# A change to a kernel

A Trainium2 kernel in Tile for eight cores. Each change is traced through the code before it is run; then its result is given, and at the end why.

## The inputs

From the reference program:

~~~python
D_MODEL = 2048
BATCH = 1
SEQ = 256
DEPTH = 2
N_META = 16
EPS = 1e-6
NEG = -1e30
ATT_BLOCK = 128
SWA_HEADS = 16
SWA_KV_HEADS = 4
SWA_HEAD_DIM = 64
SWA_WINDOW = 128
MLA_HEADS = 16
MLA_Q_RANK = 512
MLA_KV_RANK = 256
MLA_NOPE_DIM = 64
MLA_ROPE_DIM = 32
MLA_V_DIM = 64
ROPE_THETA = 10000.0
REC_EXPAND = 128
REC_HEADS = D_MODEL // REC_EXPAND
REC_VDIM = D_MODEL // REC_HEADS
REC_CHUNK = 64
D_FF = 5632
CONV_WIDTH = 3
N_ATT_LAYERS = (DEPTH + 1) // 2
N_REC_LAYERS = DEPTH // 2
SWA_Q = SWA_HEADS * SWA_HEAD_DIM
SWA_KV = SWA_KV_HEADS * SWA_HEAD_DIM
ATT_IN = SWA_Q + 2 * SWA_KV + MLA_Q_RANK + MLA_KV_RANK + MLA_ROPE_DIM
ATT_OUT = SWA_Q + MLA_HEADS * MLA_V_DIM
REC_K = REC_HEADS * REC_EXPAND
REC_V = REC_HEADS * REC_VDIM
REC_IN = 2 * REC_K + 2 * REC_V
kernel_name = 'hybrid_swa_mla_hgrn2_convffn_meta'
_drawn_inputs = setup_float32
def setup_float32(seed: int = 0) -> dict:
    key = jax.random.key(0)
    ks = jax.random.split(key, 24)
    f32 = jnp.float32
    def w(k, shape, fan_in):
        return jax.random.normal(k, shape, f32) * (fan_in ** -0.5)
    def gain(k, shape):
        return 1.0 + 0.02 * jax.random.normal(k, shape, f32)
    NA, NR = N_ATT_LAYERS, N_REC_LAYERS
    return {
        'x': jax.random.normal(ks[0], (BATCH, SEQ, D_MODEL), f32),
        'meta_tokens': jax.random.normal(ks[1], (N_META, D_MODEL), f32),
        'mix_norm': gain(ks[2], (DEPTH, D_MODEL)),
        'ffn_norm': gain(ks[3], (DEPTH, D_MODEL)),
        'final_norm': gain(ks[4], (D_MODEL,)),
        'att_w_in': w(ks[5], (NA, D_MODEL, ATT_IN), D_MODEL),
        'att_sinks': 0.5 * jax.random.normal(ks[6], (NA, SWA_HEADS), f32),
        'mla_q_norm': gain(ks[7], (NA, MLA_Q_RANK)),
        'mla_w_uq': w(ks[8], (NA, MLA_Q_RANK, MLA_HEADS * (MLA_NOPE_DIM + MLA_ROPE_DIM)), MLA_Q_RANK),
        'mla_kv_norm': gain(ks[9], (NA, MLA_KV_RANK)),
        'mla_w_ukv': w(ks[10], (NA, MLA_KV_RANK, MLA_HEADS * (MLA_NOPE_DIM + MLA_V_DIM)), MLA_KV_RANK),
        'att_w_out': w(ks[11], (NA, ATT_OUT, D_MODEL), ATT_OUT),
        'rec_w_in': w(ks[12], (NR, D_MODEL, REC_IN), D_MODEL),
        'rec_lower_bounds': jax.random.normal(ks[13], (NR, REC_K), f32),
        'rec_out_norm': gain(ks[14], (NR, REC_VDIM)),
        'rec_w_out': w(ks[15], (NR, REC_V, D_MODEL), REC_V),
        'ffn_w_up': w(ks[16], (DEPTH, D_MODEL, D_FF), D_MODEL),
        'ffn_w_gate': w(ks[17], (DEPTH, D_MODEL, D_FF), D_MODEL),
        'ffn_conv_w': w(ks[18], (DEPTH, CONV_WIDTH, D_FF), CONV_WIDTH),
        'ffn_conv_b': 0.01 * jax.random.normal(ks[19], (DEPTH, D_FF), f32),
        'ffn_w_down': w(ks[20], (DEPTH, D_FF, D_MODEL), D_FF),
    }
def setup_float32(seed=0):
    import zlib
    import numpy as np
    out = dict(_drawn_inputs(seed))
    spreads = {}
    factors = {'mix_norm': 3.524,
     'final_norm': 8.204,
     'att_sinks': 64.0,
     'mla_q_norm': 8.0,
     'mla_kv_norm': 8.0,
     'rec_out_norm': 18.172,
     'ffn_conv_b': 39.971,
     'ffn_norm': 8.0}
    for name, (base, spread) in spreads.items():
        noise = np.random.default_rng([zlib.crc32(name.encode()), seed]).standard_normal(out[name].shape)
        drawn = base * np.exp(spread * noise) if base else spread * noise
        out[name] = jnp.asarray(drawn.astype(out[name].dtype))
    for name, factor in factors.items():
        out[name] = (out[name] * factor).astype(out[name].dtype)
    return out
def setup_inputs():
    return {k: jnp.asarray(v).astype(jnp.bfloat16) for k, v in setup_float32(0).items()}
~~~

## The kernel

This version passes the check below. Parts that the changes do not touch are left out, as marked.

~~~python
import numpy as np
import ml_dtypes
import concourse.bass as bass
from concourse import mybir
A = mybir.AluOpType
F = mybir.ActivationFunctionType
X = mybir.AxisListType.X
BF, F16, F32, I32 = mybir.dt.bfloat16, mybir.dt.float16, mybir.dt.float32, mybir.dt.int32
CORES = ("core_a", "core_b", "hbm")
EPS = 1e-6
D = 2048
HALVES = ((0, 144, ((0, 72), (72, 72))), (144, 128, ((144, 128),)))
KT = ((0, 72), (72, 72), (144, 128))
YS = 16.0
AS = 64.0
WARM = 44
EBUFS = 9
# ... lines 18 to 39 left out
def _consts16():
# ... lines 41 to 52 left out
    for nm, m in (("swa", swa), ("mla", mla)):
# ... lines 54 to 60 left out
    lv = [s == t]
# ... lines 62 to 83 left out
def kernel(tc, ins, outs):
    nc = tc.nc
    V, S, P, T = nc.vector, nc.scalar, nc.gpsimd, nc.tensor
# ... lines 87 to 90 left out
    pp = persist.__enter__()
# ... lines 92 to 97 left out
    pz = tc.sbuf_pool(name="s1p", bufs=1)
    pz_ = pz
    pz = pz.__enter__()
    def mm():
        return pm.tile([128, 512], F32, name="mm", tag="mm")
    def tp(dt=F32):
        return pt.tile([128, 512 if dt == F32 else 1024], dt, name="tp", tag="tp")
    wdmas = []
# ... lines 106 to 112 stand in the diff
                mybir.DependencyInfo(mybir.DependencyClass.Sync, mybir.DependencyReason.DATA),
                reason="keep the DMA queues shallow for the exchanges",
            )
        wdmas.append(d)
        return d
    def queue_after(ins, other):
        tc.add_manual_dep(
            ins.ins, other.ins.name,
# ... lines 121 to 127 stand in the diff
    rot, selm = _consts32()
    dA, dB = nc.inline_tensor(a16, name="c16a"), nc.inline_tensor(b16, name="c16b")
    dR, dS = nc.inline_tensor(rot, name="crot"), nc.inline_tensor(selm, name="csel")
    dbf = nc.inline_tensor(np.eye(128).astype(ml_dtypes.bfloat16), name="cbf")
    xA = pz.tile([72, 2, 256], BF, name="xA")
# ... lines 133 to 140 stand in the diff
    sel = pe.tile([24, 256], F32, name="sel")
    lraw = pe.tile([128, 1], BF, name="lraw")
    sraw = pe.tile([128, 2], BF, name="sraw")
    wuq_raw = pe.tile([128, 4, 192], BF, name="wuq_raw")
    wukv = pe.tile([128, 2, 256], BF, name="wukv")
    cwraw = pe.tile([8, 704], BF, name="cwraw")
    oraw = pp.tile([128, 1], BF, name="oraw")
    la = nc.scalar.dma_start
# ... lines 149 to 173 stand in the diff
    C16 = {n: t16a[:, o:o + w] for n, (o, w) in oa.items()} | {n: t16b[:, o:o + w] for n, (o, w) in ob.items()}
    id16 = C16["ident"]
    onesb = pp.tile([128, 128], BF, name="onesb")
    warm = pz.tile([128, 128], BF, name="warm")
    P.memset(warm[:], 0.0)
    wps = mm()
    for _ in range(WARM):
# ... lines 181 to 189 left out
    eps1, epsy, clamp, eps2, lnsc = (cst[:, k:k + 1] for k in range(5))
    gains = pp.tile([128, 2, 5], F32, name="gains")
    gsc = pp.tile([128, 2, 5], F32, name="gsc")
    gps = tp(BF)
    for c in range(2):
        T.transpose(gps[:, 8 * c:8 * c + 5], graw[:, 128 * c:128 * c + 128], identb[0:5, 0:5])
        V.tensor_copy(gains[:, c, :], gps[:, 8 * c:8 * c + 5])
    V.tensor_scalar(gsc[:], gains[:], 1.0 / YS, None, A.mult)
    lgain = pe.tile([128, 1], F32, name="lgain")
    sink = pe.tile([128, 2], F32, name="sink")
# ... lines 200 to 206 stand in the diff
        V.tensor_copy(lgain[0:96, :], lraw[0:96, :])
        V.tensor_copy(sink[:], sraw[:])
        V.tensor_scalar(nsink[:], sraw[:], -1.0, None, A.mult)
    def mla_weights():
        for h in range(2):
            P.tensor_copy(wuq[:, :, h, 0:96], wuq_raw[:, :, 96 * h:96 * h + 96])
            P.tensor_copy(wuq[:, :, h, 96:112], wuq_raw[:, :, 96 * h + 80:96 * h + 96])
            P.tensor_copy(wuq[:, :, h, 112:128], wuq_raw[:, :, 96 * h + 64:96 * h + 80])
            P.tensor_copy(wukk[:, :, 64 * h:64 * h + 64], wukv[:, :, 128 * h:128 * h + 64])
    def late_consts():
        V.tensor_copy(ogain[:], oraw[:])
        ps = tp(BF)
        for j in range(6):
            m = 128 if j < 5 else 64
            T.transpose(ps[0:m, 8 * j:8 * j + 8], cwraw[:, 128 * j:128 * j + m], identb[0:8, 0:8])
        V.tensor_copy(cw[:, 0:5, :], ps[:, 0:40].rearrange("p (j r) -> p j r", j=5))
        V.tensor_copy(cw[0:64, 5, :], ps[0:64, 40:48])
    N = [h[1] for h in HALVES]
# ... lines 225 to 230 left out
    ssg = [[lssg[i][0:8, :]] + [sh(pp, [8, N[i]], F32, f"ssg{i}_{k}") for k in range(1, 5)] for i in range(2)]
    hg = [sh(pp, [128, 8, 2, N[i]], F16, f"hg{i}") for i in range(2)]
    og = [[sh(pp, [128, 8, N[i]], F16, f"og{i}_{k}") for k in range(2)] for i in range(2)]
    actg = [[sh(pp, [128, 8 if j < 5 else 4, N[i]], F16, f"act{i}_{j}") for j in range(6)] for i in range(2)]
    zd = [[sh(pe, [128, 8, N[i]], F16, f"zd{i}_{k}") for k in range(3)] for i in range(2)]
    latg = [sh(pe, [128, 6, N[i]], F16, f"latg{i}") for i in range(2)]
    hs = [pp.tile([128, 2, N[i]], F32, name=f"hs{i}") for i in range(2)]
    NSEM = 62
    with tc.collective(replica_groups=G, shared_outs=[t[:] for t in shared], sems=NSEM) as cc:
        nsem = [0]
        def send(dst, src, acq, **how):
            sem = cc.sems[nsem[0]]
            nsem[0] += 1
            inc = cc.remote_dma_broadcast_einops(dst, src, remote_sem=sem, **how)
            cc.wait_inc(sem, inc, acquire=[acq[:]])
# ... lines 246 to 248 left out
        def rows_to_rstd(i, g8, scale, eps, name, lo=0):
            n = N[i] - lo
            ps = tp()
            T.matmul(ps[:, 0:n], ones32[:], g8[:, lo:], start=True, stop=True)
            r = pp.tile([128, n], F32, name=name, tag=f"rstd{i}", bufs=2)
            rms(r[:], ps[:, 0:n], scale, eps)
            return r
# ... lines 256 to 262 left out
        def send_ss(pool, i, sq, k, lo=0):
            n = N[i] - lo
            ps = tp()
            for c in range(2):
                T.matmul(ps[0:1, 0:n], onesb[:, 0:1], sq[:, c, :], start=c == 0, stop=c == 1)
            row = pool.tile([1, n], F32, name="ssrow", tag=f"ssrow{i}", bufs=2)
            V.tensor_copy(row[:], ps[0:1, 0:n])
            send(ssg[i][k][:, lo:], row[:], ssg[i][k], repeat="R p t -> S (R p) t")
        s1st = {}
        def s1a(i):
            t0, n, tiles = HALVES[i]
            ps = tp(BF)
            pv = ps[:, 0:2 * n].rearrange("p (c t) -> p c t", c=2)
            for c in range(2):
                for k, (q0, qn) in enumerate(tiles):
                    src = xA[:, k, 128 * c:128 * c + 128] if i == 0 else xB[:, 128 * c:128 * c + 128]
# ... lines 279 to 283 left out
            sq = pz.tile([128, 2, n], BF, name=f"sq1{i}")
            S.activation(sq[:], pv, F.Square)
            s1st[i] = h1, sq
        def s1b(i):
            t0, n, tiles = HALVES[i]
            h1, sq = s1st[i]
            zq = pz.tile([128, 8, n], F16, name=f"zq{i}")
            zkv = pz.tile([128, 8, n], F16, name=f"zkv{i}")
            zl = pz.tile([128, 6, n], F16, name=f"zl{i}")
            zr = pz.tile([128, n], F16, name=f"zr{i}")
            def group(lts, evict):
                ps = mm()
                for k, lt in enumerate(lts):
                    for c in range(2):
                        T.matmul(ps[:, k * n:k * n + n], lt(c), h1[:, c, :], start=c == 0, stop=c == 1)
                evict(ps[:, 0:len(lts) * n].rearrange("p (k t) -> p k t", t=n))
            def lat(a):
                o, w = (512, 4) if a < 4 else (1024, 2)
                return lambda c: w1[c][:, o + a % 4:o + 128 * w:w]
            group([lat(a) for a in range(0, 3)], lambda p: V.tensor_copy(zl[:, 0:3, :], p))
            group([lat(a) for a in range(3, 6)], lambda p: S.copy(zl[:, 3:6, :], p))
            ps = tp()
            for c in range(2):
# ... lines 307 to 316 stand in the diff
                def ev(p, j0=j0):
                    for s2 in range(2):
                        dst = zkv[:].rearrange("p (j s) t -> p j s t", s=2)[:, j0:j0 + 2, s2, :]
                        (S.copy if s2 else V.tensor_copy)(dst, p)
                group([lambda c, j=j: wkv[c][:, 128 * j:128 * j + 128] for j in range(j0, j0 + 2)], ev)
            send(zd[i][1][:], zkv[:], zd[i][1][:], rearrange="R p S t -> S p R t")
            send(zd[i][2][96:128], zr[96:128, :], zd[i][2][96:128], repeat="R p t -> S p R t")
            yield
            for g, (a, b) in enumerate(((0, 3), (3, 6), (6, 8))):
                group([lambda c, k=k: w1q[c][:, 128 * k:128 * k + 128] for k in range(a, b)],
                      lambda p, a=a, b=b, g=g: lastev.append((S.copy if g % 2 else V.tensor_copy)(zq[:, a:b, :], p)))
            send(zd[i][0][:], zq[:], zd[i][0][:], rearrange="R p S t -> S p R t")
            yield
        def residual(i, pss, scale, gi, ssk, lo=0):
# ... lines 331 to 339 left out
            sq = pp.tile([128, 2, n], BF, name="sq", tag=f"sq{i}")
# ... lines 341 to 345 left out
        def ship(i, y, lo=0):
            send(hview(i, lo).rearrange("p r c t -> p r (c t)"), y[:].rearrange("p c t -> p (c t)"), hg[i][:],
                 repeat="R p f -> S p R f")
        def proj(i, w, srcs, gi, ssk, lo=0):
            n = N[i] - lo
            pss = [mm(), mm()]
            for z0 in (0, 8):
# ... lines 353 to 377 stand in the diff
            for j in range(5):
                for k in range(2):
                    wload(wdn[l][j][:, 4 * k:4 * k + 4, :], dv[4 * k:4 * k + 4, 128 * j:128 * j + 128, :].rearrange("r p n -> p r n"))
            dl = dv[:, 640:704, :].rearrange("r (a p) n -> a r p n", a=4)
            for a in range(4):
                ld(out=wdn[l][5][:, a, :], in_=dl[a])
        abuf = [pp.tile([128, 274], F16, name=f"abuf{j}") for j in range(6)]
        for j in range(6):
            P.memset(abuf[j][:, 0:2], 0.0)
        def ffn_up(l, i, ssk):
            lo = 14 if l == 1 and i == 0 else 0
            t0, nl = HALVES[i][0] + lo, N[i] - lo
# ... lines 390 to 399 stand in the diff
                        T.matmul(dst, wf(k), hv[:, k // 2, k % 2, la:], start=k == 0, stop=k == 15)
                if j < 5:
                    def col(s_):
                        if j < 2:
                            return lambda k: wa[l][k // 8][:, k % 8, s_, 128 * j:128 * j + 128]
                        o = 512 * s_ + 128 * (j - 2)
                        return lambda k: wb[l][k // 4][:, k % 4, o:o + 128]
                    gate, up = ps[:, 0:nl], ps[:, 256:256 + n]
                    run(gate, col(1))
                    run(up, col(0), la)
                else:
                    run(ps[:, 0:nl], lambda k: wb[l][k // 4][:, k % 4, 384:512])
                    gate, up = ps[64:128, 0:nl], ps[0:64, la:nl]
                if j == 0:
                    r16 = rows_to_rstd(i, ssg[i][ssk], 1.0 / (D * YS * YS), epsy, f"r16_{l}{i}", lo)
                rg = r16[0:m, :] if j < 5 else r16[64:128, :]
# ... lines 416 to 452 stand in the diff
        V.memset(lsel[0:64, 0:1], 1.0)
        V.memset(lsel[64:96, 1:2], 1.0)
        everything = {mybir.EngineType.PE, mybir.EngineType.Activation, mybir.EngineType.DVE, mybir.EngineType.Pool}
        order = tc.manual_schedule(engines=everything)
        order.__enter__()
# ... lines 458 to 462 left out
        km = [pe.tile([128, 272], F16, name=f"km{h}") for h in range(2)]
        def redsum(dst, src, rows, lhsT):
            for r in range(8):
# ... lines 466 to 473 stand in the diff
            lsq = pe.tile([128, n], BF, name=f"lsq{i}")
            cg = pe.tile([128, n], F16, name=f"cg{i}")
# ... lines 476 to 481 stand in the diff
            V.tensor_tensor(kvT[:, t0:t0 + n], pskv[:, 0:n], rstd[:], A.mult)
            yield
            ps = tp()
            T.matmul(ps[0:2, 0:n], lsel[0:96, :], lsq[0:96, :], start=True, stop=True)
            row = pe.tile([2, n], F32, name=f"lrow{i}")
            V.tensor_copy(row[:], ps[0:2, 0:n])
            send(lssg[i][8:24, :], row[:], lssg[i][8:24, :], repeat="R p t -> S (R p) t")
# ... lines 489 to 515 left out
        def attend(i, nm, lhs, rhs, vals, sinks, o):
            t0, n, tiles = HALVES[i]
            nk = t0 + n
            qn = tiles[0][1]
# ... lines 520 to 524 left out
            nm_ = pe.tile([128, 4], F32, name="nm" + u)
            for a in range(2):
                ps = mm()
                if i == 0:
                    pv = ps[0:72, 0:288].rearrange("p (h k) -> p h k", h=2)
                    ent = [(a, h, pv[:, h, :], C16["big"][0:72, 0:72], mask[0:72, 144 * a:144 * a + 144]) for h in range(2)]
                    red, dst = pv, nm_[0:72, 2 * a:2 * a + 2]
                else:
                    ent = [(0, a, ps[:, 0:272], C16["big"], mask)]
                    red, dst = ps[:, 0:272], nm_[:, a:a + 1]
# ... lines 535 to 545 left out
            Pt = pt_.tile([128, 2 * 2 * 144], F16, name="P" + u)
# ... lines 547 to 588 left out
        def s3_swa(i):
            yield from attend(i, "swa",
                   lambda h, q0, qn: qs[i][h][:, q0:q0 + qn],
                   lambda h, nk: kvT[0:64, 0:nk],
                   lambda h, kt, kn: vs[0:kn, kt, :], True, osb[i][0])
            send(og[i][0][:], osb[i][0][:], og[i][0][:], repeat="R p t -> S p R t")
            yield
        def s3_lat(i):
# ... lines 597 to 602 stand in the diff
            ln = pe.tile([128, 2, n], F32, name=f"ln{i}")
            S.activation(ln[:], ps[:, 0:2 * n].rearrange("p (s t) -> p s t", s=2), F.Ln, bias=eps2)
            fq = pe.tile([128, n], F32, name=f"fq{i}")
            rk = pe.tile([128, n], F32, name=f"rk{i}")
            S.activation(fq[:], ln[:, 0, :], F.Exp, scale=-0.5, bias=lnsc)
            S.activation(rk[:], ln[:, 1, :], F.Exp, scale=-0.5)
            V.tensor_tensor(fq[64:128, :], fq[64:128, :], rott[64:128, t0:t0 + n], A.mult)
            ps = tp()
            for k, (q0, _) in enumerate(tiles):
# ... lines 612 to 631 stand in the diff
                V.tensor_tensor(km[h][0:64, t0:t0 + n], pk[64 * h:64 * h + 64, 0:n], rk[64 * h:64 * h + 64, :], A.mult)
            for k in range(c):
                S.mul(vm[0:qn, 2 * i + k, :], pk[0:qn, 256 + 128 * k:384 + 128 * k], y[0:qn, k:k + 1])
            yield
        def s3_mla(i):
            yield from attend(i, "mla",
                   lambda h, q0, qn: qm[i][h][:, q0:q0 + qn],
                   lambda h, nk: km[h][:, 0:nk],
                   lambda h, kt, kn: vm[0:kn, kt, 64 * h:64 * h + 64], False, osb[i][1])
            send(og[i][1][:], osb[i][1][:], og[i][1][:], repeat="R p t -> S p R t")
            yield
        gens = {f"{nm}{i}": f(i) for nm, f in (("S", s2), ("W", s3_swa), ("L", s3_lat), ("M", s3_mla)) for i in range(2)}
        def att_proj(i):
            return proj(i, wout, [(k, og[i][k // 8][:, k % 8, :]) for k in range(16)], 2, 1)
# ... lines 646 to 691 stand in the diff
        pr = recp.__enter__()
        ffn_load_down(0)
        wri = [pr.tile([128, 16, 256], BF, name=f"wri{s_}") for s_ in range(4)]
        rw = ins["rec_w_in"][0].rearrange("(c p) (s n) -> s p c n", p=128, s=4)
# ... lines 696 to 709 stand in the diff
        k16 = [pr.tile([128, 2, N[i]], F16, name=f"k16_{i}") for i in range(2)]
        bs = [pr.tile([128, 2, N[i]], F32, name=f"bs{i}") for i in range(2)]
        iT = [pr.tile([128, 2, N[i]], F16, name=f"iT{i}") for i in range(2)]
        sgg = [pr.tile([128, 2, N[i]], F16, name=f"sgg{i}") for i in range(2)]
        am = [pr.tile([128, 2, 128], F16, name=f"am{i}") for i in range(2)]
        for i in range(2):
            P.memset(am[i][:], 0.0)
        kA = pr.tile([128, 2, 144], F16, name="kA")
        vr = pr.tile([128, 2, 3, 128], F16, name="vr")
        lev = C16["lev"].rearrange("p (l o t) -> p l o t", l=6, o=1)
        def rec_in(i, ssk):
            n = N[i]
            for s_ in (1, 0, 2, 3):
                ps = mm()
                for h in range(2):
                    for k in range(16):
                        T.matmul(ps[:, h * n:h * n + n], wri[s_][:, k, 128 * h:128 * h + 128], hg[i][:, k // 2, k % 2, :],
                                 start=k == 0, stop=k == 15)
# ... lines 728 to 757 stand in the diff
            b0 = 16 if i == 0 else 0
            b = bs[i]
            LV = (1, 2, 4, 8, 16, 32, 64)
# ... lines 761 to 764 left out
            def etile():
                return pr.tile([128, 2, n], F16, name="E", tag="E", bufs=EBUFS), pr.tile([128, 2, n], F32, name="D", tag="D", bufs=2)
# ... lines 767 to 785 left out
            lv = tp()[:, 0:384].rearrange("p (l h t) -> p l h t", l=6, h=2)
            l0 = tp()[0:16, 0:160].rearrange("p (l h t) -> p l h t", l=5, h=2) if i == 0 else None
            A_ = am[i]
# ... lines 789 to 795 left out
            diag(0, q16[i], k16[i])
            for li, hh in enumerate(LV):
                (x1, x2, _), (k1, _, _), (_, q2, _) = halves(Es[li], hh), halves(k16[i], hh), halves(q16[i], hh)
                V.tensor_tensor(x1, x1, k1, A.mult)
                V.tensor_tensor(x2, x2, q2, A.mult)
                if hh <= 16:
                    diag(li + 1, Es[li], Es[li])
# ... lines 803 to 823 stand in the diff
                for h in range(2):
                    for s0 in range(0, 128, 2 * hh):
                        T.matmul(ps[s0:s0 + hh, o + hh * h:o + hh * h + hh], Es[li][:, h, b0 + s0:b0 + s0 + hh],
                                 Es[li][:, h, b0 + s0 + hh:b0 + s0 + 2 * hh], start=True, stop=True)
                for s0 in range(0, 128, 2 * hh):
                    S.copy(A_[s0:s0 + hh, :, s0 + hh:s0 + 2 * hh], ps[s0:s0 + hh, o:o + 2 * hh].rearrange("p (h t) -> p h t", h=2))
            ps = mm()
            cm = []
            cross = [(Ec, 0, 16, 16, 0)] if i == 0 else [(kA, 0, 16, 0, 0), (kA, 16, 128, 0, 1)]
            for z, (kx, s0, sn, q0, vi) in enumerate(cross):
                for h in range(2):
                    T.matmul(ps[0:sn, 256 * z + 128 * h:256 * z + 128 * h + 128], kx[:, h, s0:s0 + sn], Ec[:, h, q0:q0 + 128], start=True, stop=True)
                a = pr.tile([128, 2, 128], F16, name="ac_", tag=f"ac_{i}{z}")
                S.copy(a[0:sn], ps[0:sn, 256 * z:256 * z + 256].rearrange("p (h t) -> p h t", h=2))
                cm.append((vi, sn, a))
            if i == 0:
                Dt = pr.tile([128, 2, n], F32, name="D", tag="D", bufs=2)
                P.tensor_tensor(Dt[:], b[:, :, 143:144].broadcast_to([128, 2, n]), b[:], A.subtract)
# ... lines 842 to 847 stand in the diff
                    T.matmul(po[:, h * n:h * n + 16], vr[0:16, h, 0, :], am0[:, h, :], start=True, stop=True)
                dst = po[:, h * n + b0:h * n + b0 + 128]
                for z, (vi, sn, a) in enumerate(cm):
                    T.matmul(dst, vr[0:sn, h, vi, :], a[0:sn, h, :], start=z == 0, stop=False)
                T.matmul(dst, vr[:, h, 2 * i + (1 if i == 0 else 0), :], A_[:, h, :], start=False, stop=True)
# ... lines 853 to 855 left out
            sq = pr.tile([128, 2, w], BF, name="osq", tag=f"osq{i}")
# ... lines 857 to 862 left out
            V.scalar_tensor_tensor(gr[:], gr[:], ogain[:], sgg[i][:, :, lo:], A.mult, A.mult)
            oo = pr.tile([128, 2, w], F16, name="oo", tag=f"oo{i}")
            for h in range(2):
                V.tensor_tensor(oo[:, h, :], pov[:, h, :], gr[:, h, :], A.mult)
                send(og[i][h][:, :, 0:w], oo[:, h, :], og[i][h][:], repeat="R p t -> S p R t")
            yield
# ... lines 869 to 895 stand in the diff
            for c in range(2):
                T.transpose(ps[:, 128 * c:128 * c + 128], y[:, c, :], id16)
            ot = pr.tile([128, 256], F16, name=f"ot{i}")
            V.tensor_copy(ot[:], ps[:, 0:256])
            gv = hg[i][:].rearrange("p r c t -> p (r c t)")[:, 0:2048].rearrange("p (r f) -> p r f", r=8)
            send(gv, ot[:], hg[i][:], repeat="R p f -> S p R f")
            yield
            ps = tp()
            T.matmul(ps[:, 0:1], ssg[i][4][:, lo:], ones32[:, 0:1], start=True, stop=True)
            rc = pr.tile([128, 1], F32, name=f"rc{i}")
            rms(rc[:], ps[:, 0:1], 1.0 / (D * YS * YS), epsy)
            ob_ = wri[1][:, 8 * i:8 * i + 8, :]
            for k in range(2):
                r_ = slice(4 * k, 4 * k + 4)
                if k:
                    S.mul(ob_[:, r_, :], gv[:, r_, :], rc[:])
                else:
                    V.tensor_scalar(ob_[:, r_, :], gv[:, r_, :], rc[:], None, A.mult)
# ... lines 914 to 928 stand in the diff
    recp.__exit__(None, None, None)
    for p in (pstp, psmm, persist):
        p.__exit__(None, None, None)
~~~

## The check

Each version is built for the chip and then run in the instruction-level simulator with its race detector on. The run must end, and the outputs must be finite and agree with the reference within bounds. A version can fail by a data race, a semaphore race, a deadlock, NaN or inf, wrong values, a read of memory that it has not written, or a refusal by the build. The simulator fills memory that was never written with NaN and refuses most reads of bytes that still belong to an earlier tile. Tile gives a tile its slot at its first write; tiles of one tag take their slots in the order in which the code first writes them, while other ready work may be reordered; a deadlock over slots is found when the kernel is built.

## Change 1, to the kernel above

~~~diff
--- before.py
+++ after.py
@@ -106,7 +106,7 @@
     ld = nc.sync.dma_start
     def wload(dst, src, depth=3, after=None):
         d = ld(out=dst, in_=src)
-        dep = after if after is not None else wdmas[-depth].ins if len(wdmas) >= depth else None
+        dep = after.ins if after is not None else wdmas[-depth].ins if len(wdmas) >= depth else None
         if dep is not None:
             tc.add_manual_dep(
                 d.ins, dep.name,
@@ -121,7 +121,6 @@
             mybir.DependencyInfo(mybir.DependencyClass.NoSync, mybir.DependencyReason.DATA),
             reason="its data comes late",
         )
-    S.preload_act_table_set("natural_log_exp_and_others")
     pk16a, pk16b = _consts16()
     a16, oa = _pack(pk16a, np.float16)
     b16, ob = _pack(pk16b, np.float16)
@@ -133,8 +132,10 @@
     xB = pz.tile([128, 256], BF, name="xB")
     identb = pp.tile([128, 128], BF, name="identb")
     graw = pz.tile([5, 256], BF, name="graw")
-    w1 = [pz.tile([128, 1312], BF, name=f"w1{c}") for c in range(2)]
-    w1q = [pz.tile([128, 1024], BF, name=f"w1q{c}") for c in range(2)]
+    w1t = [pp.tile([128, 8, 256], BF, name=f"w1t{k}", tag=f"wd{k}")[:].rearrange("p a n -> p (a n)") for k in range(4)]
+    w1 = [w1t[c][:, 0:1312] for c in range(2)]
+    w1q = [w1t[2][:, 1024 * c:1024 * c + 1024] for c in range(2)]
+    wkv = [w1t[3][:, 512 * c:512 * c + 512] for c in range(2)]
     t16a = pp.tile([128, a16.shape[1]], F16, name="t16a")
     t16b = pp.tile([128, b16.shape[1]], F16, name="t16b")
     rott = pe.tile([128, 816], F32, name="rott")
@@ -149,25 +150,34 @@
     la(out=xA[0:16, 0, :], in_=ins["meta_tokens"][:, :])
     la(out=xA[16:72, 0, :], in_=ins["x"][0, 0:56, :])
     la(out=xA[:, 1, :], in_=ins["x"][0, 56:128, :])
+    ld(out=identb[:], in_=dbf[:, :])
     for c in range(2):
-        ld(out=w1[c][:], in_=ins["att_w_in"][0, 128 * c:128 * c + 128, 1024:2336])
-    la(out=identb[:], in_=dbf[:, :])
+        ld(out=w1[c], in_=ins["att_w_in"][0, 128 * c:128 * c + 128, 1024:2336])
     la(out=graw[0:2, :], in_=ins["mix_norm"][:, :])
     la(out=xB[:], in_=ins["x"][0, 128:256, :])
     la(out=graw[2:4, :], in_=ins["ffn_norm"][:, :])
     la(out=graw[4:5, :], in_=ins["final_norm"].rearrange("(o p) -> o p", o=1))
+    S.preload_act_table_set("natural_log_exp_and_others")
     for c in range(2):
-        ld(out=w1q[c][:], in_=ins["att_w_in"][0, 128 * c:128 * c + 128, 0:1024])
+        ld(out=w1q[c], in_=ins["att_w_in"][0, 128 * c:128 * c + 128, 0:1024])
+    for o, src, w in ((0, "mla_q_norm", 4), (64, "mla_kv_norm", 2)):
+        for a in range(w):
+            ld(out=lraw[o + 16 * a:o + 16 * a + 16, :], in_=ins[src].rearrange("o (q a) -> a q o", a=w)[a])
     ld(out=t16a[:], in_=dA[:, :])
-    for a in range(6):
-        src, w = ("mla_q_norm", 4) if a < 4 else ("mla_kv_norm", 2)
-        ld(out=lraw[16 * a:16 * a + 16, :], in_=ins[src][0].rearrange("(q a) -> a q", a=w)[a % 4].rearrange("(q o) -> q o", o=1))
+    wout = [pe.tile([128, 8, 256], BF, name=f"wout{k}") for k in range(2)]
+    def wout_load(k):
+        wload(wout[k // 2][:, 4 * (k % 2):4 * (k % 2) + 4, :],
+              ins["att_w_out"][0, 512 * k:512 * k + 512, :].rearrange("(c p) n -> p c n", p=128), 9)
+    wout_load(0)
+    wout_load(1)
     ld(out=rott[64:128, :], in_=dR[:, :])
     ld(out=sel[:], in_=dS[:, :])
+    ld(out=wuq_raw[:], in_=ins["mla_w_uq"][0].rearrange("(p a) n -> p a n", a=4))
+    ld(out=wukv[:], in_=ins["mla_w_ukv"][0].rearrange("(p a) n -> p a n", a=2))
+    wout_load(2)
+    wout_load(3)
     ld(out=sraw[:], in_=ins["att_sinks"][0:1, :].broadcast_to([128, 2]))
     ld(out=t16b[:], in_=dB[:, :])
-    ld(out=wuq_raw[:], in_=ins["mla_w_uq"][0].rearrange("(p a) n -> p a n", a=4))
-    ld(out=wukv[:], in_=ins["mla_w_ukv"][0].rearrange("(p a) n -> p a n", a=2))
     ld(out=cwraw[0:6, :], in_=ins["ffn_conv_w"].rearrange("l i p -> (l i) p"))
     ld(out=cwraw[6:8, :], in_=ins["ffn_conv_b"][:, :])
     ld(out=oraw[:], in_=ins["rec_out_norm"].rearrange("a p -> p a"))
@@ -200,7 +210,6 @@
     nsink = pe.tile([128, 2], F32, name="nsink")
     ogain = pp.tile([128, 1], F32, name="ogain")
     cw = pp.tile([128, 6, 8], F32, name="cw")
-    wkv = [pz.tile([128, 512], BF, name=f"wkv{c}") for c in range(2)]
     wuq = pe.tile([128, 4, 2, 128], BF, name="wuq")
     wukk = pe.tile([128, 2, 128], BF, name="wukk")
     def small_consts():
@@ -307,10 +316,6 @@
                 T.matmul(ps[96:128, 0:n], w1[c][:, 1280:1312], h1[:, c, :], start=c == 0, stop=c == 1)
             V.tensor_copy(zr[96:128, :], ps[96:128, 0:n])
             send(zd[i][2][0:96], zl[:], zd[i][2][0:96], rearrange="R (S q) a t -> S (a q) R t", sizes={"q": 16})
-            if i == 0:
-                for c in range(2):
-                    V.tensor_copy(wkv[c][:].rearrange("p (j s d) -> p j s d", j=4, s=2),
-                                  w1[c][:, 0:512].rearrange("p (s j d) -> p j s d", s=2, j=4))
             send_ss(pz, i, sq, 0)
             yield
             for j0 in range(0, 4, 2):
@@ -353,25 +358,27 @@
                 for c in range(2):
                     for z, (k, s_) in enumerate(srcs[z0:z0 + 8], z0):
                         T.matmul(pss[c][:, 0:n], w[k // 8][:, k % 8, 128 * c:128 * c + 128], s_, start=z == 0, stop=z == 15)
+                yield
             y, sq = residual(i, pss, 1.0, gi, ssk, lo)
             ship(i, y, lo)
-            return lambda: send_ss(pp, i, sq, ssk, lo)
-        wa, wb, wdn = {}, {}, {}
-        def ffn_load_up(l, depth=3):
+            yield
+            send_ss(pp, i, sq, ssk, lo)
+            yield
+        wa, wb, wdn, ysave = {}, {}, {}, {}
+        def ffn_load_up(l, depth=3, after=None):
             wa[l] = [pp.tile([128, 8, 2, 256], BF, name=f"wa{l}{k}", tag=f"wa{k}") for k in range(2)]
             wb[l] = [pp.tile([128, 4, 960], BF, name=f"wb{l}{k}", tag=f"wb{k}") for k in range(4)]
             w = [ins[nm][l].rearrange("(c p) n -> p c n", p=128) for nm in ("ffn_w_up", "ffn_w_gate")]
             for s_ in (1, 0):
                 for k in range(4):
-                    wload(wa[l][k // 2][:, 4 * (k % 2):4 * (k % 2) + 4, s_, :], w[s_][:, 4 * k:4 * k + 4, 0:256], depth)
+                    wload(wa[l][k // 2][:, 4 * (k % 2):4 * (k % 2) + 4, s_, :], w[s_][:, 4 * k:4 * k + 4, 0:256], depth, after)
+                    after = None
             for k in range(4):
                 for s_ in (1, 0):
                     wload(wb[l][k][:, :, 512 * s_:512 * s_ + 448], w[s_][:, 4 * k:4 * k + 4, 256:704], depth)
-        def ffn_copy(l, after=None):
+        def ffn_copy(l):
             for k in range(4):
-                c = V.tensor_copy(wb[l][k][:, :, 448:512], wb[l][k][:, :, 896:960])
-                if after is not None:
-                    queue_after(c, after)
+                V.tensor_copy(wb[l][k][:, :, 448:512], wb[l][k][:, :, 896:960])
         def ffn_load_down(l):
             wdn[l] = [pp.tile([128, 8 if j < 5 else 4, 256], BF, name=f"wd{l}{j}", tag=f"wd{j}") for j in range(6)]
             dv = ins["ffn_w_down"][l].rearrange("(r i) n -> r i n", r=8)
@@ -390,10 +397,9 @@
             la = 2 if lo else 0
             n = nl - la
             hv = hview(i, lo)
+            out = None
             for j in range(6):
                 m = 128 if j < 5 else 64
-                if j == 4 and i == 0:
-                    ffn_copy(l, last_w)
                 ps = mm()
                 def run(dst, wf, la=0):
                     for k in range(16):
@@ -416,37 +422,48 @@
                 a = abuf[j]
                 tap = lambda k: cw[0:m, j, 3 * l + k:3 * l + k + 1]
                 V.tensor_tensor(a[0:m, 2 + t0:2 + t0 + nl], gate, rg, A.mult)
-                w = pp.tile([128, n], F32, name="w", tag="w", bufs=3)
-                last_w = V.scalar_tensor_tensor(w[0:m, :], up, 1.0 / AS, r16[0:m, la:], A.mult, A.mult)
                 c1 = pp.tile([128, n], F32, name="c1", tag="c1", bufs=3)
                 b0 = t0 + la
                 S.activation(c1[0:m, :], a[0:m, 2 + b0:2 + b0 + n], F.Identity, bias=cw[0:m, j, 6 + l:7 + l], scale=tap(2))
+                w = pp.tile([128, n], F32, name="w", tag="w", bufs=3)
+                V.scalar_tensor_tensor(w[0:m, :], up, 1.0 / AS, r16[0:m, la:], A.mult, A.mult)
+                if out is not None:
+                    out()
                 V.scalar_tensor_tensor(c1[0:m, :], a[0:m, 1 + b0:1 + b0 + n], tap(1), c1[0:m, :], A.mult, A.add)
                 V.scalar_tensor_tensor(c1[0:m, :], a[0:m, b0:b0 + n], tap(0), c1[0:m, :], A.mult, A.add)
                 V.tensor_tensor(w[0:m, :], w[0:m, :], c1[0:m, :], A.mult)
                 sg = pp.tile([128, n], F32, name="sg", tag="sg", bufs=3)
                 sigmoid(sg[0:m, :], c1[0:m, :], c1[0:m, :])
-                ac = pp.tile([128, n], F16, name="ac", tag="ac", bufs=6)
-                V.tensor_tensor(ac[0:m, :], w[0:m, :], sg[0:m, :], A.mult)
-                dst = actg[i][j][:, :, 0:n]
-                if j < 5:
-                    send(dst, ac[:], actg[i][j][:], repeat="R p t -> S p R t")
-                else:
-                    send(dst, ac[0:64, :], actg[i][j][:], repeat="R (a q) t -> S (R q) a t", sizes={"q": 16})
+                def out(j=j, m=m, w=w, sg=sg):
+                    ac = pp.tile([128, n], F16, name="ac", tag="ac", bufs=6)
+                    V.tensor_tensor(ac[0:m, :], w[0:m, :], sg[0:m, :], A.mult)
+                    dst = actg[i][j][:, :, 0:n]
+                    if j < 5:
+                        send(dst, ac[:], actg[i][j][:], repeat="R p t -> S p R t")
+                    else:
+                        send(dst, ac[0:64, :], actg[i][j][:], repeat="R (a q) t -> S (R q) a t", sizes={"q": 16})
                 yield
+            out()
+            yield
         def ffn_down(l, i, gi, ssk):
             lo = 16 if l == 1 and i == 0 else 0
             n = N[i] - lo
             pss = [mm(), mm()]
-            for c, j in (*((c, j) for j in range(4) for c in range(2)), (0, 4), (0, 5), (1, 4), (1, 5)):
+            for js in (((c, j) for j in range(2) for c in range(2)),
+                       (*((c, j) for j in (2, 3) for c in range(2)), (0, 4), (0, 5), (1, 4), (1, 5))):
+                for c, j in js:
                     nr = 8 if j < 5 else 4
                     for r in range(nr):
                         T.matmul(pss[c][:, 0:n], wdn[l][j][:, r, 128 * c:128 * c + 128], actg[i][j][:, r, 0:n],
                                  start=j == 0 and r == 0, stop=j == 5 and r == nr - 1)
+                yield
             y, sq = residual(i, pss, AS, gi, ssk, lo)
             if l == 0:
                 ship(i, y)
-            return y, lambda: send_ss(pp, i, sq, ssk, lo)
+            ysave[l, i] = y
+            yield
+            send_ss(pp, i, sq, ssk, lo)
+            yield
         lastev = []
         lsel = pe.tile([128, 2], BF, name="lsel")
         V.memset(lsel[0:96, :], 0.0)
@@ -466,8 +483,6 @@
                 T.matmul(dst, lhsT, src[rows, r, :], start=r == 0, stop=r == 7)
         def s2(i):
             t0, n, tiles = HALVES[i]
-            rstd = rows_to_rstd(i, ssg[i][0], 1.0 / D, eps1, f"r1_{i}")
-            yield
             full = slice(0, 128)
             psl = mm()
             redsum(psl[0:96, 0:n], zd[i][2], slice(0, 96), id16[0:96, 0:96])
@@ -476,6 +491,8 @@
             S.mul(cg[0:96, :], psl[0:96, 0:n], lgain[0:96, :])
             send(latg[i][:], cg[0:96, :], latg[i][:], repeat="R (a q) t -> S (R q) a t", sizes={"q": 16})
             S.activation(lsq[0:96, :], psl[0:96, 0:n], F.Square)
+            yield
+            rstd = rows_to_rstd(i, ssg[i][0], 1.0 / D, eps1, f"r1_{i}")
             yield
             pskv = mm()
             redsum(pskv[:, 0:n], zd[i][1], full, id16)
@@ -597,6 +614,20 @@
             t0, n, tiles = HALVES[i]
             qn = tiles[0][1]
             c = len(tiles)
+            pqs = []
+            for h in range(2):
+                pq = mm()
+                for a in range(4):
+                    T.matmul(pq[:, 0:n], wuq[:, a, h, :], latg[i][:, a, :], start=a == 0, stop=a == 3)
+                pqs.append(pq)
+            pk = mm()
+            for a in range(2):
+                T.matmul(pk[:, 0:n], wukk[:, a, :], latg[i][:, 4 + a, :], start=a == 0, stop=a == 1)
+            wk = wukv[:].rearrange("p a (h s d) -> p a s h d", h=2, s=2)
+            for k, (q0, _) in enumerate(tiles):
+                for a in range(2):
+                    T.matmul(pk[0:qn, 256 + 128 * k:384 + 128 * k], latg[i][:, 4 + a, q0 - t0:q0 - t0 + qn], wk[:, a, 1],
+                             start=a == 0, stop=a == 1)
             ps = tp()
             for s_ in range(2):
                 T.matmul(ps[:, s_ * n:s_ * n + n], sel[:, 128 * s_:128 * s_ + 128], lssg[i][:], start=True, stop=True)
@@ -612,20 +643,6 @@
                 T.matmul(ps[0:qn, k:k + 1], lssg[i][:, q0 - t0:q0 - t0 + qn], sel[:, 128:129], start=True, stop=True)
             y = pe.tile([128, 2], F32, name=f"rkc{i}")
             rms(y[0:qn, 0:c], ps[0:qn, 0:c], 1.0, eps2[0:qn, :])
-            pqs = []
-            for h in range(2):
-                pq = mm()
-                for a in range(4):
-                    T.matmul(pq[:, 0:n], wuq[:, a, h, :], latg[i][:, a, :], start=a == 0, stop=a == 3)
-                pqs.append(pq)
-            pk = mm()
-            for a in range(2):
-                T.matmul(pk[:, 0:n], wukk[:, a, :], latg[i][:, 4 + a, :], start=a == 0, stop=a == 1)
-            wk = wukv[:].rearrange("p a (h s d) -> p a s h d", h=2, s=2)
-            for k, (q0, _) in enumerate(tiles):
-                for a in range(2):
-                    T.matmul(pk[0:qn, 256 + 128 * k:384 + 128 * k], latg[i][:, 4 + a, q0 - t0:q0 - t0 + qn], wk[:, a, 1],
-                             start=a == 0, stop=a == 1)
             yield
             for h, pq in enumerate(pqs):
                 V.tensor_tensor(qm[i][h][:], pq[:, 0:n], fq[:], A.mult)
@@ -646,46 +663,30 @@
         def go(steps):
             for g in steps.split():
                 next(gens[g])
+        U = {(l, i): ffn_up(l, i, 1 if l == 0 else 3) for l in range(2) for i in range(2)}
+        Dn = {(l, i): ffn_down(l, i, 2 if l == 0 else 4, 2 if l == 0 else 4) for l in range(2) for i in range(2)}
+        for c in range(2):
+            V.tensor_copy(wkv[c].rearrange("p (j s d) -> p j s d", j=4, s=2),
+                          w1[c][:, 0:512].rearrange("p (s j d) -> p j s d", s=2, j=4))
         s1a(0)
         s1a(1)
-        z0, z1 = s1b(0), s1b(1)
+        gens["Z0"], gens["Z1"] = s1b(0), s1b(1)
+        go("Z0 Z0 Z0 Z1")
         small_consts()
-        for _ in range(3):
-            next(z0)
-        next(z1)
-        go("S0 S0")
-        next(z1)
+        go("S0 S0 Z1")
         mla_weights()
-        next(z1)
-        late_consts()
+        go("Z1")
         pz_.__exit__(None, None, None)
         attp = tc.sbuf_pool(name="attp", bufs=1)
         pt_ = attp.__enter__()
-        def split_load(pool, nm, src, depth=3):
-            w = [pool.tile([128, 8, 256], BF, name=f"{nm}{k}") for k in range(2)]
-            for k in range(4):
-                wload(w[k // 2][:, 4 * (k % 2):4 * (k % 2) + 4, :], src[512 * k:512 * k + 512, :].rearrange("(c p) n -> p c n", p=128), depth)
-            return w
-        wout = split_load(pt_, "wout", ins["att_w_out"][0], 2)
-        tc.add_manual_dep(
-            wdmas[0].ins, lastev[-1].ins.name,
-            mybir.DependencyInfo(mybir.DependencyClass.Sync, mybir.DependencyReason.DATA), reason="the first exchange goes ahead",
-        )
-        ffn_load_up(0, 2)
+        ffn_load_up(0, 3, lastev[-1])
         osb = [[pt_.tile([128, N[i]], F16, name=f"o{i}{k}") for k in range(2)] for i in range(2)]
-        go("S0 S0 S1 S1 S0 S0 S0 W0 S1 S1 L0 L0 W0 M0 S1 S1 S1 W0 M0 W1 W0 M0 L1 M0 L1 W1 M1 W1 M1 W1")
-        p0 = att_proj(0)
-        go("M1")
-        p0()
-        go("M1")
-        order.__exit__(None, None, None)
-        order = tc.manual_schedule(engines={mybir.EngineType.PE, mybir.EngineType.Pool})
-        order.__enter__()
-        U = {(l, i): ffn_up(l, i, 1 if l == 0 else 3) for l in range(2) for i in range(2)}
-        next(U[0, 0])
-        p1 = att_proj(1)
-        next(U[0, 0])
-        p1()
+        gens |= {"P0": att_proj(0), "P1": att_proj(1), "U0": U[0, 0], "U1": U[0, 1], "D0": Dn[0, 0], "D1": Dn[0, 1]}
+        go("S1 S1 S0 S0 S0 S0 S0 L0 L0 W0 S1 S1 M0 W0 S1 S1 M0 W0 S1 M0 W0")
+        late_consts()
+        go("M0 L1 L1 P0 W1 P0 P0 M1 W1 M1 U0 P0 W1 W1 U0 M1 M1 U0 P1 P1 P1")
+        ffn_copy(0)
+        go("U0 P1 U0 U0 U0")
         attp.__exit__(None, None, None)
         early.__exit__(None, None, None)
         recp = tc.sbuf_pool(name="recp", bufs=1)
@@ -696,14 +697,13 @@
         for s_ in (1, 0, 2, 3):
             for k in range(4):
                 wload(wri[s_][:, 4 * k:4 * k + 4, :], rw[s_][:, 4 * k:4 * k + 4, bass.ds(pid * 256, 256)])
-        for g in (U[0, 0], U[0, 1]):
-            for _ in g:
-                pass
-        wro = split_load(pr, "wro", ins["rec_w_out"][0])
+        go("U1 U1 U1 U1 U1 U1 U1")
+        wro = [pr.tile([128, 8, 256], BF, name=f"wro{k}") for k in range(2)]
+        for k in range(4):
+            wload(wro[k // 2][:, 4 * (k % 2):4 * (k % 2) + 4, :],
+                  ins["rec_w_out"][0, 512 * k:512 * k + 512, :].rearrange("(c p) n -> p c n", p=128))
         ffn_load_up(1)
-        _, p0 = ffn_down(0, 0, 1, 2)
-        _, p1 = ffn_down(0, 1, 1, 2)
-        p0()
+        go("D0 D0 D0 D1 D0 D1 D1")
         ffn_load_down(1)
         RT = (((0, 16), (16, 128)), ((0, 128),))
         q16 = [pr.tile([128, 2, N[i]], F16, name=f"q16_{i}") for i in range(2)]
@@ -728,30 +728,38 @@
                 if s_ == 1:
                     r16 = rows_to_rstd(i, ssg[i][ssk], 1.0 / (D * YS * YS), epsy, f"rr_{i}")
                     rb = r16[:].rearrange("p (o t) -> p o t", o=1).broadcast_to([128, 2, n])
+                yield
                 pv = ps[:, 0:2 * n].rearrange("p (h t) -> p h t", h=2)
                 if s_ == 2:
                     V.tensor_tensor(iT[i][:], pv, rb, A.mult)
                     yield
+                    V.tensor_tensor(q16[i][:], zq_[:], sq_[:], A.mult)
+                    yield
+                    continue
+                if s_ == 3:
                     for h in range(2):
                         pz = tp(F16)
                         for k, (q0, qn) in enumerate(RT[i]):
                             T.transpose(pz[0:qn, 128 * k:128 * k + 128], iT[i][:, h, q0:q0 + qn], id16)
                             S.copy(vr[0:qn, h, 2 * i + k, :], pz[0:qn, 128 * k:128 * k + 128])
                     yield
-                    continue
                 z = pr.tile([128, 2, n], F32, name="z", tag=f"z{i}", bufs=2)
-                zt = pr.tile([128, 2, n], F32, name="zt", tag="zt")
                 V.tensor_tensor(z[:], pv, rb, A.mult)
                 if s_ == 1:
                     softplus_neg(z[:], z[:])
                     for h in range(2):
                         V.tensor_tensor_scan(bs[i][:, h, :], onesb[:, 0:1].broadcast_to([128, n]), z[:, h, :], 0.0, A.mult, A.add)
-                    S.activation(zt[:], z[:], F.Exp, scale=-1.0)
-                    S.activation(k16[i][:], zt[:], F.Identity, bias=1.0, scale=-1.0)
+                    yield
+                    S.activation(z[:], z[:], F.Exp, scale=-1.0)
+                    S.activation(k16[i][:], z[:], F.Identity, bias=1.0, scale=-1.0)
                 else:
+                    zt = pr.tile([128, 2, n], F32, name="zt", tag="zt")
                     softplus_neg(zt[:], z[:])
                     S.activation(zt[:], zt[:], F.Exp, scale=-1.0)
-                    (V if s_ == 0 else P).tensor_tensor((q16 if s_ == 0 else sgg)[i][:], z[:], zt[:], A.mult)
+                    if s_ == 0:
+                        zq_, sq_ = z, zt
+                    else:
+                        P.tensor_tensor(sgg[i][:], z[:], zt[:], A.mult)
                 yield
         def rec_core(i):
             n = N[i]
@@ -803,21 +811,8 @@
             if i == 0:
                 V.tensor_tensor(Ec[:, :, 16:144], q16[0][:, :, 16:144], Ec[:, :, 16:144], A.mult)
                 V.tensor_tensor(Ec[:, :, 0:16], k16[0][:, :, 0:16], Ec[:, :, 0:16], A.mult)
-                t0_ = pr.tile([16, 5, 2, 16], F16, name="t0_")
-                V.tensor_tensor(t0_[:], l0, lev[0:16, 0:5, :, 0:16].broadcast_to([16, 5, 2, 16]), A.mult)
-                a0 = pr.tile([16, 2, 16], F32, name="a0")
-                V.tensor_reduce(a0[:], t0_[:].rearrange("p l h t -> p h t l"), X, A.add)
-                am0 = pr.tile([16, 2, 16], F16, name="headatt")
-                V.tensor_copy(am0[:], a0[:])
             else:
                 V.tensor_tensor(Ec[:], q16[1][:], Ec[:], A.mult)
-            tl = pr.tile([128, 6, 2, 32], F16, name="tl", tag="tl")
-            V.tensor_tensor(tl[:], lv, lev.broadcast_to([128, 6, 2, 32]), A.mult)
-            al = pr.tile([128, 2, 32], F32, name="al", tag=f"al{i}")
-            V.tensor_reduce(al[:], tl[:].rearrange("p l h t -> p h t l"), X, A.add)
-            for z in range(4):
-                c = slice(32 * z, 32 * z + 32)
-                (S.copy if z % 2 else V.tensor_copy)(A_[c, :, c], al[c, :, :])
             yield
             ps = mm()
             for li, hh, o in ((5, 32, 0), (6, 64, 64)):
@@ -842,6 +837,21 @@
                 S.activation(kA[:], Dt[:], F.Exp, scale=-1.0)
                 P.tensor_tensor(kA[:], kA[:], k16[0][:], A.mult)
             yield
+            if i == 0:
+                t0_ = pr.tile([16, 5, 2, 16], F16, name="t0_")
+                V.tensor_tensor(t0_[:], l0, lev[0:16, 0:5, :, 0:16].broadcast_to([16, 5, 2, 16]), A.mult)
+                a0 = pr.tile([16, 2, 16], F32, name="a0")
+                V.tensor_reduce(a0[:], t0_[:].rearrange("p l h t -> p h t l"), X, A.add)
+                am0 = pr.tile([16, 2, 16], F16, name="headatt")
+                V.tensor_copy(am0[:], a0[:])
+            tl = pr.tile([128, 6, 2, 32], F16, name="tl", tag="tl")
+            V.tensor_tensor(tl[:], lv, lev.broadcast_to([128, 6, 2, 32]), A.mult)
+            al = pr.tile([128, 2, 32], F32, name="al", tag=f"al{i}")
+            V.tensor_reduce(al[:], tl[:].rearrange("p l h t -> p h t l"), X, A.add)
+            for z in range(4):
+                c = slice(32 * z, 32 * z + 32)
+                (S.copy if z % 2 else V.tensor_copy)(A_[c, :, c], al[c, :, :])
+            yield
             po = mm()
             for h in range(2):
                 if i == 0:
@@ -869,27 +879,11 @@
         def rec_proj(i):
             lo = 14 if i == 0 else 0
             return proj(i, wro, [(k, og[i][k % 2][:, k // 2, 0:N[i] - lo]) for k in (*range(0, 16, 2), *range(1, 16, 2))], 3, 3, lo)
-        R = [rec_in(i, 2) for i in range(2)]
-        C = [rec_core(i) for i in range(2)]
-        def go(steps):
-            for g in steps.split():
-                next({"R": R, "C": C}[g[0]][int(g[1])])
-        go("R0")
-        p1()
-        go("C0 R0 R0 R0 R0 C0 C0 R1 C1 C0 R1 C0 R1 R1 R1 C1 C1")
-        p0 = rec_proj(0)
-        go("C1")
-        p0()
-        next(U[1, 0])
-        go("C1")
-        for _ in range(3):
-            next(U[1, 0])
-        p1 = rec_proj(1)
-        next(U[1, 0])
-        p1()
-        for g in (U[1, 0], U[1, 1]):
-            for _ in g:
-                pass
+        gens |= {f"R{i}": rec_in(i, 2) for i in range(2)} | {f"C{i}": rec_core(i) for i in range(2)}
+        gens |= {"P0": rec_proj(0), "P1": rec_proj(1), "U0": U[1, 0], "U1": U[1, 1], "D0": Dn[1, 0]}
+        go("R0 D1 R0 R0 R0 R0 C0 R0 R0 R0 R0 R0 R1 C0 C0 C0 R0 R1 R1 R1 C0 R1 C1 R1 C0 R1 R1 R1 R1 C1 C1 C1 R1 P0 P0 P0 C1 P0 U0 C1 U0 U0")
+        ffn_copy(1)
+        go("P1 P1 P1 U0 P1 U0 U0 U0 U1 U1 U1 U1 U1 U1 U1")
         def final(i, y):
             lo = N[i] - 128
             ps = tp(F16)
@@ -914,15 +908,16 @@
                 nc.sync.dma_start(out=out[0, 128 * i:128 * i + 128, 1024 * k:1024 * k + 1024].rearrange("t (r f) -> t r f", r=4),
                                   in_=ob_[:, r_, :])
             yield
-        y0, p0 = ffn_down(1, 0, 4, 4)
-        y1, p1 = ffn_down(1, 1, 4, 4)
-        p0()
-        f0 = final(0, y0)
+        gens["D1"] = Dn[1, 1]
+        go("D0 D0 D0 D1 D0")
+        f0 = final(0, ysave[1, 0])
         next(f0)
+        go("D1")
         next(f0)
-        p1()
-        f1 = final(1, y1)
+        go("D1")
+        f1 = final(1, ysave[1, 1])
         next(f1)
+        go("D1")
         next(f1)
         order.__exit__(None, None, None)
         assert nsem[0] <= NSEM, nsem[0]
~~~

### Trace

1. Hunks in order.
 - `wload`: `after` is now unwrapped with `.ins`.
 - Activation table preload moves after some loads on the scalar queue.
 - `w1`, `w1q`, `wkv` become views of `w1t`, four persistent tiles with tags `wd0`..`wd3`.
 - Load order changes, `lraw` indexing is rewritten, and `wout` moves to `pe`.
 - The `wkv` copy leaves `s1b`.
 - `proj` and `ffn_down` become generators, and `ffn_up`, a generator already, gains a yield.
 - `s2` swaps two blocks, and `s3_lat` moves its matmuls up.
 - The `go` strings are rewritten, `ffn_copy` is called explicitly, and the manual schedule stays open to the end.
 - `rec_in` and `rec_core` are split into more steps, and `z` and `zt` are reused differently.
 - The tail uses `ysave`.

2. `wload`. `ffn_load_up(0, 3, lastev[-1])` passes the value returned by a copy. `dep = after.ins`, then `dep.name`, matches `wdmas[-depth].ins`. After the first load, `after = None`. Consistent.

3. `w1t`. Each tile is [128, 2048] BF after the rearrange. `w1[c]` takes 0:1312 of tiles 0 and 1; `w1q[c]` takes halves 0:1024 and 1024:2048 of tile 2; `wkv[c]` takes 0:512 and 512:1024 of tile 3. No view overlaps another. The same tags later serve `wdn[0]`, whose tile is also [128, 8, 256]. `ffn_load_down(0)` is written after both `s1b` generators have run three steps each, so every reader of `w1t` precedes the slot's next first write. `wkv` is written by the two `V.tensor_copy` calls placed before `s1a(0)`, hence before its matmuls; its source `w1[c][:, 0:512]` is loaded earlier by `ld(out=w1[c], ...)`.

4. `lraw`. For the query norm, `o=0`, `w=4`: rows 0–15 up to 48–63. For the key norm, `o=64`, `w=2`: rows 64–79 and 80–95. The old loop used `[a % 4]` with `a` = 4, 5, giving slices 0 and 1 at rows 64 and 80. The rows are identical.

5. `s2` swap. `lsq` and `cg` depend on `psl` and `lgain`, not on `rstd`; `rstd` is first used at `kvT`, a later step. Two yields remain, so the step count is unchanged. S0 runs 2+5 = 7 steps and S1 runs 2+2+2+1 = 7, as in the old strings. `small_consts()` writes `lgain` before the first S0.

6. `rec_in` now yields 3 (s_=1) + 2 (s_=0) + 3 (s_=2) + 3 (s_=3) = 11 times. The string has R0 as 1+4+5+1 = 11 and R1 as 1+3+1+1+4+1 = 11. Is `zt`, one tag for both halves, read after it is taken again? R0's s_=0 `zt` is read at R0 step 8 (`q16`). R1 step 5 writes the next-but-one after R0 step 11, and R1 step 8 reads it before R1 step 11 writes again. No tile is displaced while live. `vr` for half 0 is written at R0 step 10, ahead of the `po` matmuls.

7. `rec_core` gains one yield; the old strings advanced each core five times, the new ones six. The internal yields in the left-out lines cannot be placed exactly. The three C0 calls are adjacent, as are three of the C1 calls, which suits `lv` and `l0` being held longer. No conflict can be shown from the printed lines.

8. `ffn_copy`. Only j=5 reads columns 384:512 of `wb`, through `wb[l][k // 4][:, k % 4, 384:512]`. U0 has run three steps (j=0, 1, 2) when `ffn_copy(0)` comes, and three again in layer 1. The copy precedes j=5. U totals are 3+4 = 7 and 7, matching six loop yields plus the one after `out()`.

9. `proj` steps. Its `yield` stands inside `for z0 in (0, 8)`, so: step 1 is z0=0, step 2 is z0=8, step 3 is `residual` and `ship`, step 4 is `send_ss(pp, i, sq, ssk, lo)`. P0 is `att_proj(0)` with `ssk=1`, so only step 4 sends into `ssg[0][1]`.

10. Does every reader of `ssg[i][k]` come after its sender's last step? For layer 0 the string is `M0 L1 L1 P0 W1 P0 P0 M1 W1 M1 U0 P0 ...`. P0 has run three times when the first U0 is reached: z0=0, z0=8, ship. The fourth P0 stands after that U0.

11. What does the first U0 step read? `U[0, 0]` is `ffn_up(0, 0, 1)`. From the loop head to its first yield, all of which is printed, j=0 runs `if j == 0: r16 = rows_to_rstd(i, ssg[i][ssk], ...)` with `ssk = 1`. That helper runs `T.matmul(ps[:, 0:n], ones32[:], g8[:, lo:], ...)` on `ssg[0][1]`. No yield comes before it, so the matmul is traced before the `send` that fills this buffer and before that send's `cc.wait_inc(sem, inc, acquire=[acq[:]])`. Tile orders by the traced sequence, so no wait on this data guards the matmul.

12. Can another line fill `ssg[0][1]` first? It is its own shared tile, `ssg0_1`; `lssg` is only index 0. The other sends with k=1 are P1's, to half 1. `residual` takes `ssk`, and some of its lines are left out, but `sq` is handed on for the explicit `send_ss`, so the printed sender is step 4. The old order was closed: `p0()` ran before `next(U[0, 0])`.

13. Could hardware order save it? The manual schedule covers the PE, and the row-sum matmul inside P0 step 4 is queued behind the U0 matmul. The Trainium skill's TensorE page says that matmuls start and complete in program order, so this core's own row cannot exist before the read. Other cores run the same program, so their rows also follow their own U0 reads; a fast peer could at best have landed some rows, never this core's own. The read therefore meets bytes never written, on every schedule.

14. Remaining places. Layer 1: `P0 P0 P0 C1 P0 U0` has step 4 before U0. U1 follows P1's fourth step in both layers. R0 follows D0's fourth, and R1 follows D1's fourth. `ysave[1, 0]` and `ysave[1, 1]` are set in D step 3, before `final`; the `ssg[i][4]` reads follow each fourth D step. `wout` is last read in P1 step 2, before `early` closes.

15. Ranking. The early read of `ssg[0][1]` in the first U0 step is certain and comes early in the kernel. A race with peers' incoming rows and NaN in `r16` would be consequences of the same misordering, but the first event is the read of unwritten memory. The forecast is a failure there.

Verdict before the run: it reads memory that it has not written, or goes out of bounds (chance of passing: 4 in 100).

### Result

The version read memory that it had not written, or went out of bounds.

~~~text
concourse.bass_interp.WorkerFailure: Worker process crashed during simulation: 1 (exit code 1), 2 (exit code 1), 3 (exit code 1), 4 (exit code 1), 5 (exit code 1), 8 (exit code 1)
Worker 1 raised RuntimeError: Attempt to read data for sbuf tensor ssg0_1_240 (id: 42) accessed memory that's uninitialized
(The other workers' errors are in this exception's `raised`, and on stderr.)
~~~

## Trying a fix

Steps 10 to 13 found this fault: worker 1's tensor `ssg0_1_240` (id 42) is `ssg[0][1]`, which the first `U0` reads before the fourth `P0` sends into it. Putting that `P0` directly before `U0` supplies the missing order.

~~~diff
--- before.py
+++ after.py
@@ -685,5 +685,5 @@
         go("S1 S1 S0 S0 S0 S0 S0 L0 L0 W0 S1 S1 M0 W0 S1 S1 M0 W0 S1 M0 W0")
         late_consts()
-        go("M0 L1 L1 P0 W1 P0 P0 M1 W1 M1 U0 P0 W1 W1 U0 M1 M1 U0 P1 P1 P1")
+        go("M0 L1 L1 P0 W1 P0 P0 M1 W1 M1 P0 U0 W1 W1 U0 M1 M1 U0 P1 P1 P1")
         ffn_copy(0)
         go("U0 P1 U0 U0 U0")
~~~

The send and its `acquire` are now traced before `rows_to_rstd` reads `ssg[0][1]`, so the matmul waits for all rows. Every generator keeps its number of steps, and no tile or semaphore is added. The other `P`, `D`, `U` and `R` steps already send before their readers. The main risk is a later fault, in tile reuse among the left-out lines of `rec_core`, that the early crash hid. Chance of passing: 92 in 100.

The patched version gave wrong values.

~~~text
AssertionError: relative error 4.738955e-01 > 2e-2
assert 0.47389554524551386 < 0.02
~~~

### A second try, on top of the first

The first fault is gone: the run ends without an unwritten read, and a second fault that the crash hid now shows, the relative error 0.4739 against the bound 2e-2. The third argument of `ffn_down` is `gi`, passed on to `residual` before `ship`; it likely picks a gain column. `graw` holds `mix_norm` in rows 0 and 1, `ffn_norm` in 2 and 3, `final_norm` in 4. The old calls were `ffn_down(0, 0, 1, 2)` and `ffn_down(0, 1, 1, 2)`, gain 1, the recurrent layer's `mix_norm`. The change's `Dn` line passes `2 if l == 0 else 4` twice, so both layer 0 calls take gain 2, the `ffn_norm` of layer 0. A repair has to supply `gi` 1 and keep `ssk` 2. The other calls, with `gi` 2, 3 and 4, agree with the old ones.

~~~diff
--- before.py
+++ after.py
@@ -665,5 +665,5 @@
                 next(gens[g])
         U = {(l, i): ffn_up(l, i, 1 if l == 0 else 3) for l in range(2) for i in range(2)}
-        Dn = {(l, i): ffn_down(l, i, 2 if l == 0 else 4, 2 if l == 0 else 4) for l in range(2) for i in range(2)}
+        Dn = {(l, i): ffn_down(l, i, 1 if l == 0 else 4, 2 if l == 0 else 4) for l in range(2) for i in range(2)}
         for c in range(2):
             V.tensor_copy(wkv[c].rearrange("p (j s d) -> p j s d", j=4, s=2),
~~~

With gain 1 in layer 0 the recurrent layer receives the old scaling again, and layer 1 keeps gain 4. The two norms differ in factor, 3.524 against 8.0, and in their drawn entries, which fits an error of this size. Only an index changes, so slots, semaphores and order stay as in the run that ended. What remains is the risk of another wrong value in the reordered steps, none of which shows in the printed lines. Chance of passing: 95 in 100.

The patched version passed the check.

The run of the first patch confirms the order: the unwritten read is gone. The last run confirms that only the gain index then stood between the kernel and the bound; what `residual` does with `gi` is left out, so its use was inferred. Not run on a chip, the patch cures both faults. In layer 0 it gives up queueing the first `U0` matmuls ahead of `P0`'s row sum. No printed line needs further mending.

## Why change 1 failed

Of the accesses of the acquired buffer, a declared count holds back only those that are traced after its `cc.wait_inc(sem, inc, acquire=[acq[:]])` (a settled fact of the tools). The old code kept that order by running `p0()` before `next(U[0, 0])`.

The second fault breaks another rule: a gain index must name the norm of the layer that reads the shipped rows. What leaves layer 0's `ffn_down` goes to `rec_in`, so the index is 1. It came through a positional argument, and neither the build nor the race detector judges a valid but wrong index; only the comparison with the reference does. The literal calls `ffn_down(0, 0, 1, 2)` and `ffn_down(0, 1, 1, 2)` held it before.

A chip would be harmed by both (not run). Nothing holds the PE for that count, and matmuls start and complete in program order (the Trainium skill's TensorE page), so this core's row sum follows the read and `r16` would be built at least partly from stale bytes. The wrong gain column needs no timing at all.

The trace in hindsight. Steps 9 to 11 decided it, and step 12's sole sender agrees with the tile in the message. Recounted, they hold.

Step 6 is false in "R1 step 5 writes the next-but-one after R0 step 11": the `zt` tiles come at R0 steps 5 and 11, then R1 steps 5 and 11, so R1 step 5 writes the next one.

The trace passed over one altered argument, `gi` in the `Dn` line. The failing read hid it; with the order mended, the run ended in wrong values.

Step 7 rested on left-out lines of `rec_core`. The patched version, which leaves `rec_core` unchanged, passed.

To carry over. When a deferred send becomes a generator step and a schedule string interleaves it, check for each consumer that the step holding the send and its `wait_inc` is traced before the consumer's read, counting yields on both sides. When literal calls are folded into a comprehension, compare every argument with the old calls.
